# A change to a kernel

A Trainium2 kernel in Tile. Each change is traced through the code before it is run; then its result is given, and at the end why.

## The inputs

From the reference program:

~~~python
D_MODEL = 1024
BATCH = 1
SEQ = 256
DEPTH = 1
LRU_WIDTH = 1024
LRU_HEADS = 16
LRU_HEAD_DIM = LRU_WIDTH // LRU_HEADS
LRU_CONV = 4
LRU_C = 8.0
HYENA_WIDTH = 1024
HYENA_ORDER = 2
HYENA_CONV = 3
FILTER_EMB = 33
FILTER_BANDS = (FILTER_EMB - 1) // 2
FILTER_HIDDEN = 64
DECAY_FAST = 0.3
DECAY_SLOW = 1.5
DECAY_TARGET = 1e-2
N_BRANCHES = 2
IN_COLS = 2 * LRU_WIDTH + (HYENA_ORDER + 1) * HYENA_WIDTH + N_BRANCHES * D_MODEL
N_EXPERTS = 16
CAPACITY_FACTOR = 2
D_FF_EXPERT = 2 * D_MODEL
EPS = 1e-6
DEPTH_2 = 2
CHUNK = 64
N_MEM = 256
HEAD_DIM = 64
A_HEADS = 6
A_WIDTH = A_HEADS * HEAD_DIM
A_DECAY_LORA = 32
A_ICLR_LORA = 32
A_VRES_LORA = 32
A_GATE_LORA = 64
A_GN_EPS = 64e-5
A_PROJ = 3 * A_WIDTH + A_DECAY_LORA + A_ICLR_LORA + A_GATE_LORA
B_HEADS = 6
B_WIDTH = B_HEADS * HEAD_DIM
B_PREV_CHUNKS = 8
B_BAND = (B_PREV_CHUNKS + 1) * CHUNK
REL_MAX = 256
N_REL = CHUNK - 1 + REL_MAX + 1
C_GROUPS = 4
C_GROUP_DIM = 64
C_WIDTH = C_GROUPS * C_GROUP_DIM
X_HEADS = 4
def setup_inputs(seed=0):
    out = dict(first_inputs(seed))
    for name, value in second_inputs(seed + 1).items():
        if name != "x":
            out[name + "_2"] = value
    return out
def setup_inputs(seed=0):
    import zlib
    import numpy as np
    out = dict(_drawn_inputs(seed))
    spreads = {}
    factors = {'g_mix': 3.905,
     'lru_b_r': 8.0,
     'lru_b_i': 8.0,
     'conv_b_b': 8.0,
     'filt_b1': 5.806,
     'filt_b2': 2.816,
     'filt_freq': 8.0,
     'g_ffn': 3.399,
     'g_final': 4.459,
     'a_k_k_2': 8.0,
     'a_gn_b_2': 6.207,
     'b_q_gain_2': 5.756,
     'b_k_gain_2': 5.164,
     'norm_cross_2': 4.269,
     'norm_mem_2': 2.908,
     'x_q_gain_2': 4.378,
     'x_k_gain_2': 4.433}
    for name, (base, spread) in spreads.items():
        noise = np.random.default_rng([zlib.crc32(name.encode()), seed]).standard_normal(out[name].shape)
        drawn = base * np.exp(spread * noise) if base else spread * noise
        out[name] = __import__('jax').numpy.asarray(drawn.astype(out[name].dtype))
    for name, factor in factors.items():
        out[name] = (out[name] * factor).astype(out[name].dtype)
    return out
~~~

## The kernel

This version passes the check below. Parts that the changes do not touch are left out, as marked.

~~~python
import itertools
import math
from contextlib import ExitStack, contextmanager
import numpy as np
import concourse.bass as bass
import concourse.tile as tile
from concourse import mybir
from concourse.masks import make_identity
F32 = mybir.dt.float32
F32R = mybir.dt.float32r
BF16 = mybir.dt.bfloat16
AF = mybir.ActivationFunctionType
OP = mybir.AluOpType
PSUM = bass.MemoryType.PSUM
AX = mybir.AxisListType.X
P = 128
T = 256
D = 1024
KT = 8
CW = 2048
# ... lines 21 to 24 left out
def lay_A(w):
    K, N = w.shape
    return np.ascontiguousarray(
        w.reshape(K // 512, 4, 128, N // 512, 512).transpose(3, 0, 2, 1, 4)).reshape(-1, 128, CW)
# ... lines 29 to 36 left out
def filter_constants():
# ... lines 38 to 42 left out
    lo, hi = math.log(1e-2) / 1.5, math.log(1e-2) / 0.3
    deltas = np.abs(np.linspace(lo, hi, D, dtype=f32))
    decay = np.exp(-t * deltas[None, :]).astype(f32)
    return z, decay
# ... lines 47 to 53 left out
VEC1 = [("g_mix", 8), ("caw", 32), ("cab", 8), ("cbw", 72), ("cbb", 24), ("br", 16), ("bi", 16),
        ("lam", 16), ("fbias", 16), ("fb1", 1), ("fb2", 1), ("ff0", 1), ("ff1", 1), ("sgn", 1), ("g_ffn", 8),
# ... lines 56 to 97 left out
def pack(inputs):
    I = {k: np.asarray(v) for k, v in inputs.items()}
# ... lines 100 to 107 left out
    A["lru_w"] = np.ascontiguousarray(bd.transpose(1, 0, 2, 3, 4)).reshape(2, 128, CW)
    vec = {
# ... lines 110 to 115 left out
        "g_ffn": col(I["g_ffn"][0]), "g_final": col(I["g_final"]),
    }
    A["vec1"] = np.concatenate([vec[n] for n, _ in VEC1], axis=1)
    z, decay = filter_constants()
# ... lines 120 to 127 left out
    A["decay"] = np.ascontiguousarray(decay.reshape(128, 2, D))
    A["dft"] = dft_constants()
# ... lines 130 to 147 left out
    A["memT"] = np.ascontiguousarray(I["mem_2"][0].T.reshape(KT, 128, T).transpose(1, 0, 2)).reshape(128, CW)
# ... lines 149 to 166 left out
    full = np.where((ki // 64 <= qi // 64)[None, None], rel[:, :, idx], np.float32(-1e30))
# ... lines 168 to 172 left out
    for l in range(2):
        vec = {n: col(S(n)[l]) for n in ("norm_ffn1", "norm_mix", "norm_cross", "norm_mem", "norm_ffn2")}
        vec.update(mu=col(S("a_mu")[l][np.r_[1152:1280, 384:1152, 0:384]]), w0=col(S("a_w0")[l]), a0=col(S("a_a0")[l]), k_k=col(S("a_k_k")[l]),
# ... lines 176 to 181 left out
    A["w_gate"] = I["w_gate"][0].reshape(16, KT, 128, CW)
    A["w_up"] = I["w_up"][0].reshape(16, KT, 128, CW)
    A["w_down"] = np.ascontiguousarray(
        I["w_down"][0].reshape(16, 4, 4, 128, 2, 512).transpose(0, 2, 4, 3, 1, 5)).reshape(16, 4, 2, 128, CW)
    A["g_final"] = np.ascontiguousarray(np.broadcast_to(I["g_final"][None, :], (128, D)))
    return A
def run(g):
    for _ in g:
        pass
# ... lines 191 to 201 stand in the diff
        nc = s.nc
        pool = lambda n, b, **k: ctx.enter_context(tc.tile_pool(name=n, bufs=b, **k))
        s.const = pool("const", 1)
        s.ring = pool("ring", 4)
        s.spl = pool("spl", 3)
        s.sm = pool("sm", 2)
        s.t2 = pool("t2", 5)
        s.acc = pool("acc", 6, space=PSUM)
        s.tr = pool("tr", 2, space=PSUM)
        s.ident = s.const.tile([P, P], F32, name="ident")
        make_identity(nc, s.ident)
# ... lines 213 to 218 stand in the diff
        return s.t2.tile(shape, dt, name="tmp", tag="tmp")
    def bank(s, shape, name="acc"):
        return s.acc.tile(shape, F32, name=name, tag="acc")
    def trb(s, shape, name="trb"):
        return s.tr.tile(shape, F32, name=name, tag="tr")
    def load_vec(s, key, spec, pool=None):
# ... lines 225 to 229 left out
    def wload(s, ap, shape=None):
        t = s.ring.tile([P, CW], F32, name="wc", tag="ring")
# ... lines 232 to 234 left out
    def wload2(s, ap, n):
        t = s.ring.tile([P, CW], F32, name="wc", tag="ring")
        s.nc.sync.dma_start(t[:, :n], ap)
        return t[:, :n]
    def wsplit(s, w, eng=None):
        n = w.shape[1]
        h = s.spl.tile([P, 1024], F32R, name="wh")
        l = s.spl.tile([P, 1024], F32R, name="wl")
        s.nc.scalar.copy(h[:, :n], w)
# ... lines 244 to 250 left out
    def split2(s, src, h, l):
        s.nc.scalar.copy(h, src)
# ... lines 253 to 279 left out
    def rs_pow(s, ss, scale, eps, n):
        nc = s.nc
        ms = s.sm.tile([P, n], F32, name="ms", tag=f"ms{n}")
        nc.vector.tensor_scalar(ms, ss, scale, eps, op0=OP.mult, op1=OP.add)
        r = s.sm.tile([P, n], F32, name="rs", tag=f"rs{n}")
        s.powed = nc.gpsimd.tensor_tensor(r, ms, s.neghalf[:, :n], op=OP.pow)
        return r
    def to_T(s, src, g, h, l, kps=range(4)):
        nc = s.nc
        for kp in kps:
# ... lines 290 to 294 left out
            for j in range(2):
                k = 2 * kp + j
                a = nc.scalar.activation(h[:, k, :], ps[:, j, :], AF.Copy, scale=g(k))
# ... lines 298 to 300 left out
    def turn(s, g):
        s.hT = [s.late.tile([P, KT, T], F32R, name=n, tag=n) for n in ("hTh", "hTl")]
# ... lines 303 to 325 left out
    def lin_T_steps(s, ap, xT, evac, early=False):
        ps = s.bank([P, 2, T])
# ... lines 328 to 340 left out
    def braid(s, *gens):
        live = [[0, n, i, g] for i, (g, n) in enumerate(gens)]
        while live:
            e = min(live, key=lambda e: ((e[0] + 0.5) / e[1], e[2]))
            e[0] += 1
            if next(e[3], StopIteration) is StopIteration:
                live.remove(e)
    def lin_A_steps(s, aps, xT, kts, evac, cols=512):
        pss = [s.bank([P, cols], name=f"lA{t}") for t in range(2)]
        n = 0
        def halves():
# ... lines 352 to 357 left out
        for p in halves():
            h, l = [v.rearrange("p (k c) -> p k c", c=cols) for v in p]
            for i, (w, x) in enumerate(((h, xT[0]), (h, xT[1]), (l, xT[0]))):
                for kk in range(2):
                    for t in range(2):
                        s.nc.tensor.matmul(pss[t], x[:, n + kk, t * P:t * P + P], w[:, kk, :],
                                           start=n + kk + i == 0, stop=i == 2 and n + kk == kts - 1)
# ... lines 365 to 372 left out
        with s.tc.tile_pool(name="phmix", bufs=1) as s.sl:
# ... lines 374 to 376 left out
    def mixer(s):
        nc, A, vec = s.nc, s.A, s.nc.vector
        V, VS = s.V1 = s.load_vec("vec1", VEC1, s.sl)
        first = s.slot("X", "first", [P, 1472])
        fs, hid1, hid = first[:, 0:448], first[:64, 448:704], first[:, 704:960]
        dfwd = first[:, 960:1472].rearrange("p (i c) -> p i c", c=P)
        nc.scalar.dma_start(fs, A["filt_small"])
        for b in range(2):
# ... lines 385 to 396 stand in the diff
            a, k = s.tmp([n, T]), s.tmp([n, T])
            vec.tensor_scalar(a, ps[:n, :], b, f, op0=OP.add, op1=OP.mult)
            yield
            magic = 1.5 * 2.0 ** 23
            eng.tensor_scalar(k, a, float(1.0 / (2 * math.pi)), magic, op0=OP.mult, op1=OP.add)
            eng.tensor_scalar(k, k, -magic, None, op0=OP.add)
# ... lines 403 to 417 left out
        hn = s.slot("z", "hn", [P, 2, D])
        r = s.rstd_halves(s.x)
        next(sir1)
        for b in range(2):
            cs = slice(512 * b, 512 * b + 512)
            first = [nc.scalar.activation(hn[:, 0, cs], s.x[:, 0, cs], AF.Copy, scale=r[:, 0:1]),
                     vec.tensor_scalar(hn[:, 1, cs], s.x[:, 1, cs], r[:, 1:2], None, op0=OP.mult), s.powed]
        hT = (s.slot("hTh", "hTh", [P, KT, T], F32R), s.slot("hTl", "hTl", [P, KT, T], F32R))
        with after(first):
            next(sir1)
# ... lines 428 to 430 left out
            nc.sync.dma_start(dfwd, A["dft"][:, 0:4])
            nc.sync.dma_start(dft, A["dft"][:, 4:8])
        with after(first):
# ... lines 434 to 443 left out
            dr = [s.sl.tile([P, 4, P], F32R, name=f"dft{i}") for i in range(2)]
            s.split2(dfwd, *dr)
        def halves(q, xh, xl, out):
            pe, po = s.bank([P, 512]), s.bank([P, 512])
# ... lines 448 to 452 left out
            nc.scalar.copy(t, two)
            vec.tensor_tensor(out(0), one, t, op=OP.add)
            vec.tensor_tensor(out(1), one, t, op=OP.subtract)
        def spectrum(n, K, *sds):
            w3 = s.wload2(A["filt_w3"][n], 1024)
            if n == 0:
                nc.sync.dma_start(decay, A["decay"])
            w3h, w3l = s.wsplit(w3)
            def taps(q, b):
                cs = slice(512 * b, 512 * b + 512)
                sd = s.slot(sds[b], "sd", [P, 2, 2, 512], F32R)
                for rr in range(2):
                    ps = s.bank([P, 512])
                    s.mm3(ps, [v[:, rr, :] for v in hr[q]], (w3h[:, cs], w3l[:, cs]), True, True)
                    t = s.tmp([P, 512])
                    vec.tensor_tensor(t, ps, decay[:, rr, cs], op=OP.mult)
                    s.split2(t, sd[:, 0, rr, :], sd[:, 1, rr, :])
                return lambda: halves(q, sd[:, 0], sd[:, 1], lambda f: K[q][:, f, cs])
# ... lines 471 to 480 left out
        def conv(dst, taps, wname, ch0, b):
            nt = 24 if wname == "cbw" else 8
            def evac(ps):
                for c in range(2):
                    y, ch = dst[:, c, :], ch0 + c
                    for sh, i in taps:
                        if sh == 0:
                            nc.scalar.activation(y, ps[:, c, :], AF.Identity, bias=V(b, ch),
                                                 scale=V(wname, nt * i + ch))
                    for sh, i in taps:
# ... lines 491 to 494 left out
                        elif sh > 0:
# ... lines 496 to 503 left out
        def table(dst, src, fn):
            with after(lasts):
                i = nc.scalar.activation(dst, src, fn)
            return i
        def lru(d, xa, hA, slots, th=None):
            R, G = [s.slot(q, "lru", [P, KT, T]) for q in slots[:2]]
            lw = s.wload(A["lru_w"][d]).rearrange("p (g t c) -> p g t c", g=2, t=8)
            for j in range(4):
                for g, dst, bn in ((0, R, "br"), (1, G, "bi")):
                    ps = s.bank([P, 2, T])
                    for c in range(2):
                        nc.tensor.matmul(ps[:, c, :], lw[:, g, 2 * j + c, :], xa[:, 2 * j + c, :], start=True, stop=True)
# ... lines 516 to 518 left out
                nc.gpsimd.tensor_tensor(pair(G, j), pair(G, j), pair(xa, j), op=OP.mult)
                yield
            th = s.slot(slots[2], "lru", [P, KT, T]) if th is None else th
            for k in range(8):
                lasts.append(nc.scalar.activation(th[:, k, :], R[:, k, :], AF.Tanh, scale=sp[:, 8 * d + k:8 * d + k + 1]))
# ... lines 524 to 526 left out
            for k in range(8):
                with after(lasts):
                    exps.append(nc.scalar.activation(R[:, k, :], R[:, k, :], AF.Exp,
                                                     scale=sp2[:, 8 * d + k:8 * d + k + 1]))
# ... lines 531 to 533 left out
            st = 0 if d == 0 else T - 1
            Ms = [s.tmp([P, 2, T]) for _ in range(4)]
            for j, M in enumerate(Ms):
                vec.scalar_tensor_tensor(M, pair(R, j), 1.0, pair(th, j), op0=OP.add, op1=OP.mult)
                with after(exps):
                    lasts.append(nc.scalar.activation(pair(th, j), pair(th, j), AF.Sqrt))
            yield
            for j, M in enumerate(Ms):
                vec.tensor_scalar(M, M, -1.0, 1.0, op0=OP.mult, op1=OP.add)
                vec.scalar_tensor_tensor(pair(th, j), pair(R, j), 1.0, pair(th, j), op0=OP.add, op1=OP.mult)
                nc.gpsimd.memset(pair(th, j)[:, :, st:st + 1], 1.0)
                vec.tensor_tensor(pair(G, j), pair(G, j), pair(th, j), op=OP.mult)
                for k in (2 * j, 2 * j + 1):
                    if d == 0:
                        vec.tensor_tensor_scan(hA[:, k, :], M[:, k % 2, :], G[:, k, :], 0.0, op0=OP.mult, op1=OP.add)
# ... lines 549 to 551 left out
                if d == 1:
                    nc.gpsimd.tensor_tensor(pair(hA, j), pair(hA, j), pair(th, j), op=OP.add)
                yield
        def forward(z, K, us, sds):
            def turn(b):
                sd = s.slot(sds[b], "sd", [P, 2, 2, 512], F32R)
                for rr in range(2):
# ... lines 559 to 561 left out
                    nc.scalar.copy(sd[:, 0, rr, :], ps)
                    vec.tensor_tensor(sd[:, 1, rr, :], ps, sd[:, 0, rr, :].bitcast(F32), op=OP.subtract)
                return sd
            sd = turn(0)
            yield
            for b in range(2):
                cs = slice(512 * b, 512 * b + 512)
                U = s.slot(us, "U", [P, 4, 512])
                for q in range(2):
                    halves(q, sd[:, 0], sd[:, 1], lambda f: U[:, 2 * q + f, :])
                    yield
                if b == 0:
                    sd = turn(1)
                    yield
                Y = []
                for f in range(2):
                    ur, ui, kr, ki = U[:, f, :], U[:, 2 + f, :], K[0][:, f, cs], K[1][:, f, cs]
# ... lines 579 to 593 left out
        def backward(n, j, z, K, xg):
            ps = s.bank([P, 2, 2, P])
            for c in range(2):
                ks = slice((2 * j + c) * P, (2 * j + c + 1) * P)
                for rr in range(2):
                    for q in range(2):
                        nc.tensor.matmul(ps[:, c, rr, :], K[q][:, rr, ks], dft[:, 2 * q + rr, :],
# ... lines 601 to 610 left out
        K = [s.slot(f"K{q}", f"K{q}", [P, 2, D]) for q in range(2)]
        z = s.slot("z", "z", [P, KT, T])
        with after(first):
            lam = VS("lam")
            e, q1, q2, pl, sp, sp2 = [s.sm.tile([P, 16], F32, name=f"sv{i}", bufs=1) for i in range(6)]
            vec.scalar_tensor_tensor(e, lam, -1.0, lam, op0=OP.mult, op1=OP.max)
            with after(sins):
                nc.scalar.activation(e, e, AF.Exp, scale=-1.0)
# ... lines 619 to 623 left out
            for kk in (15, 13, 11, 9, 7, 5, 3, 1):
                nc.gpsimd.tensor_tensor(pl, pl, q2, op=OP.mult)
                nc.gpsimd.tensor_scalar(pl, pl, 1.0 / kk, None, op0=OP.add)
# ... lines 627 to 631 left out
            def zx():
                yield from proj([chunk(4 + j) for j in range(4)], hT,
                                lambda j: conv(pair(z, j), tapb, "cbw", 2 * j, "cbb"))
                yield from proj([chunk(j) for j in range(4)], hT,
                                lambda j: conv(pair(xa, j), tapa, "caw", 2 * j, "cab"))
            xa = s.slot("xa", "xa", [P, KT, T])
            zx = zx()
            for _ in range(LEAD):
                next(zx)
            s.braid((zx, 16 - LEAD), (spectrum(0, K, "sd", "L1"), 5))
        hA = s.slot("hA", "hA", [P, KT, T])
        scan0 = lru(0, xa, hA, ("L0", "L1"), hA)
        xg = s.slot("X", "xg", [P, KT, T])
# ... lines 645 to 647 left out
        def scan_a():
            for _ in range(8):
                next(scan0)
                yield
        s.braid((forward(z, K, "U", ("sd", "sd")), 12), (scan_a(), 8), (gate_in(0, xg), 8))
# ... lines 653 to 658 left out
        xg1 = s.slot("U", "xg", [P, KT, T])
        s.braid((back(0, xg), 4), (scan0, 5), (gate_in(1, xg1), 8))
        xg = xg1
        ga = s.slot("X", "ga", [P, KT, T])
        def gates(dst, c0, fn):
            return proj([chunk(c0 + j) for j in range(4)], hT,
                        lambda j: lambda ps: gts.append(table(pair(dst, j), ps, fn)))
        gts = []
        def gates_a():
            yield from gates(ga, 20, AF.Sigmoid)
            lasts.extend(gts)
        scan1 = lru(1, xa, hA, ("L0", "L1", "K1"))
        def scan_b():
            for _ in range(6):
                next(scan1)
                yield
        s.braid((gates_a(), 8), (scan_b(), 6))
        ha = (s.slot("sd", "hAh", [P, KT, T], F32R), s.slot("xa", "hAl", [P, KT, T], F32R))
        def gate_a(j):
            def evac(ps):
                g = s.tmp([P, 2, T])
                gts.append(table(g, ps, AF.Gelu_apprx_tanh))
                vec.tensor_tensor(pair(hA, j), pair(hA, j), g, op=OP.mult)
                s.split2(pair(hA, j), pair(ha[0], j), pair(ha[1], j))
            return evac
        gate_a = proj([chunk(16 + j) for j in range(4)], hT, gate_a)
        for g in (scan1, scan1, gate_a, scan1, scan1) + (gate_a, gate_a, scan1) * 3:
            next(g, None)
        run(gate_a)
        K = [s.slot(f"K{q}", f"K{q}", [P, 2, D]) for q in range(2)]
        m = s.slot("hA", "m", [P, KT, T])
        s.braid((proj([("w_a_out", j) for j in range(4)], ha,
                      lambda j: lambda ps: vec.tensor_tensor(pair(m, j), ps, pair(ga, j), op=OP.mult)), 8),
                (spectrum(1, K, "L0", "L1"), 5))
        gb = s.slot("X", "gb", [P, KT, T])
        lasts[:] = gts
        gate_b = gates(gb, 24, AF.Sigmoid)
        def most():
            for _ in range(6):
                next(gate_b)
                yield
        s.braid((forward(z, K, "decay", ("L0", "L1")), 12), (most(), 6))
        zz = (s.slot("sd", "zh", [P, KT, T], F32R), s.slot("xa", "zl", [P, KT, T], F32R))
        s.braid((gate_b, 2), (back(1, xg, zz), 4))
        mm = (s.slot("K0", "mh", [P, KT, T], F32R), s.slot("K1", "ml", [P, KT, T], F32R))
# ... lines 704 to 711 left out
        def w_o(b):
            def evac(t, ps):
                xv = s.x[:, t, 512 * b:512 * b + 512]
                vec.tensor_tensor(xv, xv, ps, op=OP.add)
            return s.lin_A_steps(None, mm, 8, evac)
        run(w_o(0))
# ... lines 718 to 728 stand in the diff
        s.gw = s.slot("hsd11", "gw", [P, KT, 16], tag="hsd11")
        nc.gpsimd.tensor_tensor(s.gw, wr, s.V1[1]("g_ffn").unsqueeze(2).to_broadcast([P, KT, 16]), op=OP.mult)
# ... lines 731 to 737 stand in the diff
            ps = s.trb([P, 2, T])
            for j in range(2):
                k = 2 * kp + j
                for t in range(2):
                    nc.tensor.transpose(ps[:, j, t * P:(t + 1) * P], s.x[:, t, k * P:(k + 1) * P], s.ident)
            nc.scalar.copy(s.xT[:, 2 * kp, :], ps[:, 0, :])
            nc.vector.tensor_copy(s.xT[:, 2 * kp + 1, :], ps[:, 1, :])
        for k in range(4 * b, 4 * b + 4):
            nc.tensor.matmul(s.logits, s.gw[:, k, :], s.xT[:, k, :], start=k == 0, stop=k == KT - 1)
    def moe(s):
# ... lines 748 to 761 stand in the diff
            for c in range(2):
                nc.sync.dma_start(ts[c], ap[:, 1024 * c:1024 * c + 1024])
            return lambda j: ts[j // 2][:, 512 * (j % 2):512 * (j % 2) + 512]
        iota = s.slot("hsd00", "iota", [P, C], tag="hsd00")
        nc.gpsimd.iota(iota, pattern=[[1, C]], base=1, channel_multiplier=0,
# ... lines 767 to 775 stand in the diff
            nc.tensor.transpose(pl[:, t, :], lg[:, t * P:(t + 1) * P], s.ident[:E, :E])
        mx = s.sm.tile([P, 2], F32, name="mx", bufs=1)
        nc.vector.tensor_reduce(mx, pl, axis=AX, op=OP.max, negate=True)
        nc.vector.tensor_tensor(mx, mx, r, op=OP.mult)
        aff = s.slot("hsd01", "aff", [P, 2, E], tag="hsd01")
        sm = s.sm.tile([P, 2], F32, name="smx", bufs=1)
        for t in range(2):
            nc.scalar.activation(aff[:, t, :], pl[:, t, :], AF.Exp, scale=r[:, t:t + 1], bias=mx[:, t:t + 1],
# ... lines 784 to 787 left out
        pa = s.trb([E, T])
        for t in range(2):
            nc.tensor.transpose(pa[:, t * P:(t + 1) * P], aff[:, t, :], s.ident)
        at = s.slot("hsd10", "affT", [E, T], tag="hsd10")
        nc.scalar.copy(at, pa)
        wk = s.tmp([E, T])
        m8 = s.sm.tile([E, 8], F32, name="m8", bufs=1)
# ... lines 795 to 799 left out
        gt, eq, cum = s.tmp([E, T]), s.tmp([E, T]), s.tmp([E, T])
        cnt = s.sm.tile([E, 1], F32, name="cnt", bufs=1)
        nc.vector.tensor_scalar(gt, at, thr, 0.0, op0=OP.is_gt, op1=OP.add, accum_out=cnt)
        nc.vector.tensor_scalar(eq, at, thr, None, op0=OP.is_equal)
        ones = s.slot("hsd11", "ones16", [E, T], tag="hsd11")
        nc.gpsimd.memset(ones, 1.0)
        nc.vector.tensor_tensor_scan(cum, ones, eq, cnt, op0=OP.mult, op1=OP.add)
        nc.vector.scalar_tensor_tensor(eq, cum, float(C), eq, op0=OP.is_le, op1=OP.mult)
        nc.vector.tensor_tensor_scan(cum, gt, eq, 0.0, op0=OP.add, op1=OP.add)
        nc.vector.tensor_tensor(gt, gt, eq, op=OP.add)
        nc.vector.tensor_tensor(cum, cum, gt, op=OP.mult)
        pslot = s.trb([P, 2, E])
        for t in range(2):
# ... lines 813 to 834 stand in the diff
        for e in range(E):
            es = slice(e % 4 * C, (e % 4 + 1) * C)
            pg, pu = s.bank([P, 512]), s.bank([P, 512])
            for k in range(KT):
# ... lines 839 to 848 stand in the diff
                nc.gpsimd.tensor_copy(rep, wt[:, t, e, :].unsqueeze(1).to_broadcast([P, 4, C]))
# ... lines 850 to 857 stand in the diff
            ph = s.trb([P, 4, P])
            for t in range(4):
                nc.tensor.transpose(ph[:, t, :], h[:, t * P:(t + 1) * P], s.ident)
            ht = s.tmp([P, 4, P])
            nc.vector.tensor_copy(ht, ph)
            py = [s.bank([P, 512]), s.bank([P, 512])]
            for b in range(2):
                for t in range(4):
                    c = wload(A["w_down"][e, t, b])
# ... lines 867 to 872 stand in the diff
                nc.scalar.copy(ye, py[b])
                for t in range(2):
                    ps = s.bank([P, 512])
                    nc.tensor.matmul(ps, sc[:, t * P:(t + 1) * P], ye, start=True, stop=True)
                    nc.vector.tensor_tensor(s.x[:, t, cs], s.x[:, t, cs], ps, op=OP.add)
    def ffn(s, l, which, then, first=False):
        nc, A = s.nc, s.A
        with s.tc.tile_pool(name=f"ph{which}{l}", bufs=1) as ph:
# ... lines 881 to 883 left out
            def finish(f0, n, hs):
                for a in range(0, n, 2):
# ... lines 886 to 891 left out
                    nc.scalar.copy(hid[0][:, f:f + 2, :], ps)
                    nc.vector.tensor_tensor(hid[1][:, f:f + 2, :], ps, hid[0][:, f:f + 2, :].bitcast(F32),
                                            op=OP.subtract)
            for i in range(5):
                g = {}
                hs = {}
                def ev_gate(t, ps):
                    g[t] = s.tmp([P, 512])
                    nc.scalar.activation(g[t], ps, AF.Silu, scale=r[:, t:t + 1])
# ... lines 901 to 904 left out
                if i == 0:
                    next(gate)
                    next(gate)
                    r = s.rstd_halves(s.x)
                    if first:
# ... lines 910 to 914 left out
                        nc.scalar.activation(s.x[:, 0, :], s.x[:, 0, :], AF.Copy, scale=r1[:, 0:1])
# ... lines 916 to 924 left out
            def ev_last(t, ps):
                hs[t] = s.tmp([P, 256])
                nc.scalar.activation(hs[t], ps[:, 0:256], AF.Silu, scale=r[:, t:t + 1])
# ... lines 928 to 938 left out
    def lead(s, steps, n, then):
        for _ in range(n):
            next(steps)
        if then:
            turn = s.turn(then)
            next(turn)
# ... lines 945 to 951 left out
    def weave(s, lead, fill, n, *gens):
        gens = list(gens)
        while gens:
            for g in list(gens) if lead <= 0 else gens[:1]:
                if next(g, StopIteration) is StopIteration:
                    gens.remove(g)
            lead -= 1
            for _ in range(n):
                next(fill, None)
    def mix_(s, l):
        nc, A, ph, vec, C2 = s.nc, s.A, s.ph, s.nc.vector, s.C2
        V, VS = s.V2[l]
# ... lines 964 to 971 left out
        om = s.sm.tile([P, 10], F32, name="om", bufs=1)
        vec.tensor_scalar(om, VS("mu"), -1.0, 1.0, op0=OP.mult, op1=OP.add)
        X, Kk, Vv, R = pa[:, 0], pa[:, 1:4], pa[:, 4:7], pa[:, 7:10]
        def feat(j):
            def evac(ps):
                raw = s.tmp([P, 2, T])
                vec.tensor_tensor(raw, ps, rsb2, op=OP.mult)
                for c in range(2):
                    i = 2 * j + c
                    y = pa[:, i, :]
                    nc.scalar.activation(y, raw[:, c, :], AF.Copy, scale=om[:, i:i + 1])
# ... lines 983 to 986 left out
        next(first)
        r = s.rstd_halves(s.x)
        pb = s.trb([P, T])
        for t in range(2):
            nc.tensor.transpose(pb[:, t * P:(t + 1) * P], r[:, t:t + 1].to_broadcast([P, P]), s.ident)
        rsb = ph.tile([P, T], F32, name="rsb")
        nc.scalar.copy(rsb, pb)
        rsb2 = rsb.unsqueeze(1).to_broadcast([P, 2, T])
# ... lines 995 to 1011 left out
        def ev_qk(i):
            def evac(t, ps):
                nc.scalar.activation(qkn[:, i, t, :], ps, AF.Copy, scale=r[:, t:t + 1])
                sq = s.tmp([P, 384])
                nc.scalar.activation(sq, ps, AF.Square, scale=r[:, t:t + 1])
                vec.tensor_reduce(ss[:, i, t, :], sq.rearrange("p (h d) -> p h d", h=6), axis=AX, op=OP.add)
                vec.tensor_scalar(qms[:, i, t, :], ss[:, i, t, :], 1.0 / 64, 1e-6, op0=OP.mult, op1=OP.add)
                nc.gpsimd.tensor_tensor(qrs[:, i, t, :], qms[:, i, t, :], s.neghalf[:, :6], op=OP.pow)
            return evac
        def ev_v(t, ps):
            nc.scalar.activation(v3[:, t, :], ps, AF.Copy, scale=r[:, t:t + 1])
        qkv = itertools.chain(*[s.lin_A_steps([qk[2 * i], qk[2 * i + 1]], hT, 8, f, cols=384)
                                for i, f in enumerate((ev_qk(0), ev_qk(1), ev_v))])
        def early(i):
            for _ in range(EARLY[i]):
                next(qkv)
# ... lines 1028 to 1051 left out
        nc.gpsimd.tensor_tensor(rs[:, :, 0:6], ms, s.neghalf[:, :12].rearrange("p (a b) -> p a b", a=2), op=OP.pow)
# ... lines 1053 to 1065 left out
        nc.scalar.copy(rsT, pt)
        if l == 0:
            vec.tensor_copy(s.vfirst, Vv)
        else:
# ... lines 1070 to 1076 left out
            nc.scalar.copy(vd, ps)
# ... lines 1078 to 1096 left out
        nc.scalar.activation(flat(e1), flat(cl), AF.Exp)
        nc.scalar.activation(flat(e3), flat(e3), AF.Exp)
        nc.scalar.activation(flat(e2), flat(cl), AF.Exp, scale=-1.0)
        for p in range(2):
            hp = slice(64 * p, 64 * p + 64)
            vec.scalar_tensor_tensor(AR[hp, :, :, p, 0, :], ch(kn)[hp], -1.0, ch(e3)[hp], op0=OP.mult, op1=OP.mult)
            nc.gpsimd.tensor_tensor(AR[hp, :, :, p, 1, :], ch(R)[hp], ch(e1)[hp], op=OP.mult)
        nc.gpsimd.tensor_tensor(flat(a), flat(kn), flat(a), op=OP.mult)
        rk = [s.tmp([P, T]) for q in range(3)]
        for q in range(3):
            vec.scalar_tensor_tensor(rk[q], R[:, q, :], V("r_k", q), Kk[:, q, :], op0=OP.mult, op1=OP.mult)
# ... lines 1108 to 1110 left out
        for t in range(2):
# ... lines 1112 to 1115 left out
            nc.scalar.copy(UV[0:64, 2 * t], pv[0:64])
# ... lines 1117 to 1131 left out
        for _ in range(8 - sum(EARLY)):
            next(qkv)
        BKt = ph.tile([P, 3, 4, P], F32, name="BKt")
        for q in range(3):
# ... lines 1136 to 1138 left out
            nc.scalar.copy(BKt[:, q], ps)
        O = ph.tile([P, 6, 4, P], F32, name="Om", tag="O")
        for q in range(3):
            for cp in range(2):
                ps = s.bank([P, 2, 2, P])
# ... lines 1144 to 1147 left out
                vec.tensor_tensor(O[:, 2 * q:2 * q + 2, 2 * cp:2 * cp + 2, :].rearrange("p h c n -> p c h n"), ps,
                                  C2("mask").unsqueeze(1).unsqueeze(1).to_broadcast([P, 2, 2, P]), op=OP.mult)
        run(qkv)
        s.mem_parts(l)
        yh, yl = [s.late.tile([P, KT, T], F32R, name=n, tag=n) for n in ("hTh", "hTl")]
        ps = s.bank([P, 2, T])
        for ti in range(2):
            nc.tensor.matmul(ps[:, ti, :], pool_w[:, ti, :], pooled[:, ti, :], start=True, stop=True)
        for ti in range(2):
            nc.scalar.activation(yh[:, ti, :], ps[:, ti, :], AF.Copy, scale=V("pscale", ti))
# ... lines 1158 to 1164 left out
        for n in s.chunks(ph, V, O, UV, W64, akv, AR, BKt, eC, bn, g, yh, yl):
            for _ in range(n):
                next(fill)
        next(fill, None)
        run(rest)
    def w_out(s, l, yh, yl):
        nc = s.nc
        wo = s.A["w_out_2"][l]
        pss = [[s.bank([P, 512]) for t in range(2)] for b in range(2)]
        def part(w, a):
            return [v.rearrange("p (k c) -> p k c", c=512) for v in s.wsplit(w[:, 1024 * a:1024 * a + 1024])]
        def mms(b, hl, kk, n):
            for t in range(2):
                sl = slice(t * P, (t + 1) * P)
                s.mm3(pss[b][t], (yh[:, n, sl], yl[:, n, sl]), (hl[0][:, kk, :], hl[1][:, kk, :]), n == 0, n == 7)
        ws = [s.wload(wo[2 * b]) for b in range(2)]
        for a in range(2):
            for b in range(2):
                hl = part(ws[b], a)
                for kk in range(2):
                    mms(b, hl, kk, 2 * a + kk)
# ... lines 1186 to 1193 left out
        for b in range(2):
            hl = part(ws[b], 1)
            for kk in range(2):
                mms(b, hl, kk, 6 + kk)
# ... lines 1198 to 1200 left out
    def inverse(s, ph, O, UV, W64, akv):
        nc, vec, C2 = s.nc, s.nc.vector, s.C2
        ck = lambda gi, cp: 2 * cp + (1 if gi < 2 else 0)
        G = 6
# ... lines 1205 to 1208 left out
        for gi in range(4):
# ... lines 1210 to 1212 left out
            (nc.scalar.copy if gi % 2 else vec.tensor_copy)(dst, o)
        def prod(lhs, rhs):
            ps = s.bank([P, G, 32])
# ... lines 1216 to 1222 left out
        i32 = C2("i32").unsqueeze(1).to_broadcast([P, G, 32])
        lev = lambda i, n: C2("lev")[:, 32 * i:32 * i + 32].unsqueeze(1).to_broadcast([P, n, 32])
# ... lines 1225 to 1230 left out
        for cp in range(2):
            pk = s.bank([P, 6, 64])
# ... lines 1233 to 1236 left out
            nc.scalar.copy(akv[:, cp], pk)
            yield
        for i in range(1, 5):
            for j in range(2):
# ... lines 1241 to 1244 left out
                nc.scalar.copy(Z32[j], pz)
# ... lines 1246 to 1251 left out
        pz = s.bank([P, 12, 32])
# ... lines 1253 to 1258 left out
        for b in range(2):
            r0, r1 = slice(64 * b, 64 * b + 32), slice(64 * b + 32, 64 * b + 64)
            for j in range(2):
                it = slice(G * j, G * j + G)
                nc.scalar.copy(Z32[j][r1], pz[r1, it])
                nc.scalar.copy(W64[r0, it, 1 - b, 0:32], W32[j][r0])
                vec.tensor_copy(W64[r1, it, 1 - b, 32:64], W32[j][r1])
        yield
        pw = s.bank([P, 12, 32])
# ... lines 1268 to 1276 left out
    def chunks(s, ph, V, O, UV, W64, akv, AR, BKt, eC, bn, g, yh, yl):
# ... lines 1278 to 1282 left out
        for c in range(4):
# ... lines 1284 to 1300 left out
            py = s.bank([P, 6, 64])
            pm = s.bank([P, 3, 64])
# ... lines 1303 to 1316 left out
            nc.scalar.copy(y[yb, c // 2], py[yb])
            if c % 2:
# ... lines 1319 to 1322 left out
                vec.tensor_tensor(yt, yt, mean.unsqueeze(2).to_broadcast([P, 6, 64]), op=OP.subtract)
# ... lines 1324 to 1328 left out
                vec.tensor_tensor(yt, yt, rs.unsqueeze(2).to_broadcast([P, 6, 64]), op=OP.mult)
            yield 0 if c < 3 else 2
        for q in range(3):
# ... lines 1332 to 1336 left out
            nc.scalar.activation(o, ps, AF.Identity, bias=V("gn_b", q), scale=V("gn_g", q))
# ... lines 1338 to 1340 left out
    def attention(s, ph, l, qkn, rs, v3, yh, yl):
# ... lines 1342 to 1346 left out
        for t in range(2):
            for i, gn, f in ((0, "qg", 0.125), (1, "kg", 1.0)):
                ts = slice(t * P, (t + 1) * P)
                b = qkn[:, i, t, :].rearrange("p (h d) -> p h d", h=6)
                vec.tensor_tensor(b, b, rs[:, i, t, :].unsqueeze(2).to_broadcast([P, 6, 64]), op=OP.mult)
# ... lines 1352 to 1359 left out
        for t in range(2):
# ... lines 1361 to 1364 left out
            for hs in ((0, 2, 4), (1, 3, 5)) if t == 0 else ((0, 2), (1, 3), (4,), (5,)):
                sel = slice(hs[0], hs[-1] + 1, 2)
                ps = s.bank([P, len(hs), nk])
# ... lines 1368 to 1373 left out
                for h in hs:
                    nc.scalar.activation(S[:, h, :], S[:, h, :], AF.Exp, bias=mx[:, h:h + 1], accum_out=sm[:, h:h + 1])
                yield
            sums.append(sm)
        for t in range(2):
# ... lines 1379 to 1384 left out
            for kt in range(t + 1):
                for h0 in (0, 3):
# ... lines 1387 to 1389 left out
                    nc.scalar.copy(PT[:, kt, h0:h0 + 3, :], ps)
                yield
            ps = s.bank([P, 3, P])
# ... lines 1393 to 1398 left out
            nc.scalar.copy(yh[:, 2:5, ts], ps)
            vec.tensor_tensor(yl[:, 2:5, ts], ps, yh[:, 2:5, ts].bitcast(F32), op=OP.subtract)
            yield
    def pooling(s, ph, u):
# ... lines 1403 to 1407 left out
        al, hi = slice(0, P), slice(64, P)
        two = slice(0, 2)
        add(s1, u, 1, al, two)
        add(s2, s1, 2, hi, 0)
        add(s2, s1, 2, al, 1)
        add(s1, s2, 4, al, 1)
        add(s2, s1, 8, hi, 1)
        inv = s.C2("inv").rearrange("p (k t) -> p k t", k=2)
        lo = slice(0, 64)
        for pr, src in ((lo, s1), (hi, s2)):
# ... lines 1418 to 1424 left out
    def mem_parts(s, l):
        nc, V = s.nc, s.V2[l][0]
        h, lo = [s.ring.tile([P, KT, T], F32R, name="mT", tag="ring") for _ in range(2)]
        for k in range(KT):
# ... lines 1429 to 1431 left out
            nc.scalar.activation(h[:, k, :], raw[:, k % 2, :], AF.Copy, scale=V("norm_mem", k))
            nc.vector.scalar_tensor_tensor(lo[:, k, :], raw[:, k % 2, :], V("norm_mem", k), h[:, k, :].bitcast(F32),
                                           op0=OP.mult, op1=OP.subtract)
        s.mT = h, lo
    def fine(s, aps, xT, evac):
        pss = [s.bank([P, 512], name=f"lA{t}") for t in range(2)]
        for n in range(0, KT, 2):
            if n % 4 == 0:
                w = s.wload(aps[n // 4])
            h, l = [v.rearrange("p (k c) -> p k c", c=512) for v in s.wsplit(w[:, 512 * n % CW:512 * n % CW + 1024])]
            for i, (w_, x) in enumerate(((h, xT[0]), (h, xT[1]), (l, xT[0]))):
                for kk in range(2):
                    for t in range(2):
                        s.nc.tensor.matmul(pss[t], x[:, n + kk, t * P:t * P + P], w_[:, kk, :],
                                           start=n + kk + i == 0, stop=i == 2 and n + kk == KT - 1)
# ... lines 1447 to 1467 left out
    def head_evac(s, r, ss, ns):
        def evac(t, ps):
            s.nc.scalar.activation(ns[t], ps, AF.Copy, scale=r[:, t:t + 1])
            for j in range(2):
                junk = s.tmp([P, 256], BF16)
                s.nc.scalar.activation(junk, ps[:, 256 * j:256 * j + 256], AF.Square, scale=r[:, t:t + 1],
                                       accum_out=ss[:, t, j:j + 1])
        return evac
    def memory(s, l):
        w = s.A["x_wkv"][l]
        norms = []
        for b in range(3):
# ... lines 1480 to 1483 left out
            for n in norms:
                next(n)
                for _ in range(NL):
                    next(steps)
# ... lines 1488 to 1491 left out
    def values(s, l, b, dst):
        w = s.A["x_wkv"][l]
        yield from s.fine([w[4 + 2 * b], w[5 + 2 * b]], s.mT,
                          lambda t, ps: s.nc.scalar.activation(dst[:, t, :], ps, AF.Copy, scale=s.rm[:, t:t + 1]))
    def cross(s, l, then):
        nc, A, vec = s.nc, s.A, s.nc.vector
        with s.tc.tile_pool(name=f"phx{l}", bufs=1) as ph:
            V, VS = s.V2[l]
# ... lines 1500 to 1505 left out
            for b in range(2):
# ... lines 1507 to 1509 left out
                next(steps)
                if b == 0:
                    r = s.rstd_halves(s.x)
                for n in norms:
                    next(steps)
# ... lines 1515 to 1519 left out
            next(n)
            for _ in range(3):
                next(fill)
# ... lines 1523 to 1525 left out
            for t in range(2):
# ... lines 1527 to 1530 left out
                for hh in range(2):
                    ps = s.bank([P, 2, T])
# ... lines 1533 to 1618 left out
~~~

## The check

Each version is built for the chip and then run in the instruction-level simulator with its race detector on. The run must end, and the outputs must be finite and agree with the reference within bounds. A version can fail by a data race, a semaphore race, a deadlock, NaN or inf, wrong values, a read of memory that it has not written, or a refusal by the build. The simulator fills memory that was never written with NaN and refuses most reads of bytes that still belong to an earlier tile. Tile gives a tile its slot at its first write; tiles of one tag take their slots in the order in which the code first writes them, while other ready work may be reordered; a deadlock over slots is found when the kernel is built. The race detector takes semaphore waits and drains, with what follows from them, as order. Queue order serves between TensorE's matmuls and transposes, except in the row-tile case below; on another engine it does not order a compute instruction's write after an earlier compute instruction's read, whatever the distance. It also counts as data races, when nothing orders them, two engines on one PSUM bank and 32-partition quadrant, reads included; two matmuls from different row tiles of one tiling mode into one bank and quadrant; and two Pool instructions in which different Q7 cores both read or both write the same 16 partitions, the cores being counted from each operand's start partition. A wait on an engine's compute instruction covers its earlier compute instructions. Most reads of SBUF or PSUM bytes last written under another tensor's name are refused, padding included.

## Change 1, to the kernel above

~~~diff
--- before.py
+++ after.py
@@ -191,11 +191,10 @@
 AHEAD = 2
 LEAD = 5
 POOLED = [*range(1, 8), 13, 15, *range(20, 28)]
-RING2 = ["hTh", "hTl", "L0", "L1", "decay", "U", "z", "xa", "R", None, None, None, None, "sd"]
+RING2 = ["hTh", "hTl", "L0", "L1", "decay", "U", "z", "xa", "R", *["ring"] * 4, "hA", *["spl"] * 3, "sd"]
 NF = 3
 NL = 6
 EARLY = [0, 0, 0, 1]
-RING1 = range(9, 13)
 class Net:
     def __init__(s, ctx, tc, A):
         s.tc, s.nc, s.A, s.ctx = tc, tc.nc, A, ctx
@@ -213,6 +212,12 @@
         s.neghalf = s.const.tile([P, 16], F32, name="neghalf")
         nc.gpsimd.memset(s.neghalf, -0.5)
         s.x = s.const.tile([P, 2, D], F32, name="x")
+    @contextmanager
+    def after(s, insts):
+        with ExitStack() as st:
+            for i in insts:
+                st.enter_context(s.tc.issue_after(i.ins))
+            yield
     def slot(s, i, name, shape, dt=F32, tag=None):
         return s.sl.tile(shape, dt, name=name, tag=tag or f"s{i}")
     def tmp(s, shape, dt=F32):
@@ -385,12 +390,7 @@
             nc.sync.dma_start(s.x[:, :, 512 * b:512 * b + 512], A["x"][:, :, 512 * b:512 * b + 512])
         dft = s.sl.tile([P, 4, P], F32, name="dft")
         decay = s.slot("decay", "decay", [P, 2, D])
-        @contextmanager
-        def after(insts):
-            with ExitStack() as st:
-                for i in insts:
-                    st.enter_context(s.tc.issue_after(i.ins))
-                yield
+        after = s.after
         def siren(lhsT, rhs, n, b, f, o, eng):
             ps = s.trb([P, T])
             nc.tensor.matmul(ps[:n, :], lhsT, rhs, start=True, stop=True)
@@ -718,11 +718,11 @@
         last = w_o(1)
         for _ in range(3):
             next(last)
-        s.router_start()
+        s.router_start(gts)
         s.router_half(0)
         run(last)
         s.router_half(1)
-    def router_start(s):
+    def router_start(s, tables):
         nc = s.nc
         wr = s.slot("hsd10", "wr", [P, KT, 16], tag="hsd10")
         nc.scalar.dma_start(wr, s.A["w_router"])
@@ -731,7 +731,8 @@
         s.xT = s.slot("sd", "xT", [P, KT, T])
         s.logits = s.bank([16, T])
         warm = s.sm.tile([1, 1], F32, name="warm", bufs=1)
-        nc.scalar.activation(warm, s.neghalf[0:1, 0:1], AF.Exp)
+        with s.after(tables):
+            nc.scalar.activation(warm, s.neghalf[0:1, 0:1], AF.Exp)
     def router_half(s, b):
         nc = s.nc
         for kp in (2 * b, 2 * b + 1):
@@ -748,14 +749,13 @@
         nc, A = s.nc, s.A
         E, C = 16, 32
         loads = itertools.count()
-        s.spare = False
         V, VS = s.V1
         def wload(ap):
-            i = next(loads) % 17 if s.spare else -1
-            if i < 14:
-                t = s.ring.tile([P, CW], F32, name="wc", tag="ring") if i in RING1 else \
-                    s.slot(RING2[i] if s.spare else "hA", "wc", [P, CW])
-                s.spare = True
+            i = next(loads)
+            n = len(RING2)
+            where = "K1" if i == n else RING2[(i - (i > n)) % n]
+            if where != "spl":
+                t = s.ring.tile([P, CW], F32, name="wc", tag="ring") if where == "ring" else s.slot(where, "wc", [P, CW])
                 nc.sync.dma_start(t, ap)
                 return lambda j: t[:, 512 * j:512 * j + 512]
             ts = [s.spl.tile([P, 1024], F32, name="wc", tag=n) for n in ("wh", "wl")]
@@ -767,9 +767,10 @@
                        allow_small_or_imprecise_dtypes=True)
         r = s.rstd_halves(s.x)
         lg = s.tmp([E, T])
-        nc.scalar.copy(lg, s.logits)
+        lgc = nc.scalar.copy(lg, s.logits)
         xs = s.slot("X", "xs", [P, 2, D])
-        nc.scalar.activation(xs[:, 0, :], s.x[:, 0, :], AF.Copy, scale=r[:, 0:1])
+        with s.after([lgc]):
+            nc.scalar.activation(xs[:, 0, :], s.x[:, 0, :], AF.Copy, scale=r[:, 0:1])
         nc.vector.tensor_scalar(xs[:, 1, :], s.x[:, 1, :], r[:, 1:2], None, op0=OP.mult)
         pl = s.trb([P, 2, E])
         for t in range(2):
@@ -813,22 +814,32 @@
             nc.tensor.transpose(pslot[:, t, :], cum[:, t * P:(t + 1) * P], s.ident[:E, :E])
         ohwt = s.slot("K0", "ohwt", [P, 2, 2, E, C])
         oh, wt = ohwt[:, 0], ohwt[:, 1]
-        for t in range(2):
-            nc.vector.tensor_tensor(oh[:, t], pslot[:, t, :].unsqueeze(2).to_broadcast([P, E, C]),
-                                    iota.unsqueeze(1).to_broadcast([P, E, C]), op=OP.is_equal)
-        xes = [s.slot(q, "xe", [P, 2, KT, 4 * C]) for q in ("K1", "hA")]
-        xe = [xes[g // 2][:, g % 2] for g in range(4)]
-        def gather(g, halves=(0, 1)):
-            for kk in halves:
-                ps = s.bank([P, 4, 4 * C])
-                for k in range(4):
-                    for t in range(2):
-                        nc.tensor.matmul(ps[:, k, :], xs[:, t, (4 * kk + k) * P:(4 * kk + k + 1) * P],
-                                         oh[:, t, 4 * g:4 * g + 4].rearrange("p e c -> p (e c)"),
-                                         start=t == 0, stop=t == 1)
-                nc.vector.tensor_tensor(xe[g][:, 4 * kk:4 * kk + 4, :], ps,
-                                        VS("g_ffn", 4 * kk, 4 * kk + 4).unsqueeze(2).to_broadcast([P, 4, 4 * C]), op=OP.mult)
-        gather(0, [0])
+        def onehot(g):
+            for t in range(2):
+                nc.vector.tensor_tensor(oh[:, t, 4 * g:4 * g + 4],
+                                        pslot[:, t, 4 * g:4 * g + 4].unsqueeze(2).to_broadcast([P, 4, C]),
+                                        iota.unsqueeze(1).to_broadcast([P, 4, C]), op=OP.is_equal)
+        onehot(0)
+        xe = {}
+        def gather(g, kk, lo, hi):
+            if (g, kk) not in xe:
+                if g == 1 and kk == 0:
+                    both = s.slot("K1", "xe", [P, 2, 2, 4, 4 * C])
+                    xe.update({(i, j): both[:, i - 1, j] for i in (1, 2) for j in range(2)})
+                elif g in (0, 3):
+                    xe[g, kk] = s.slot("", "xe", [P, 4, 4 * C], tag=("dft", "dft0")[kk])
+            n = hi - lo
+            ps = s.bank([P, 4, n * C])
+            for k in range(4):
+                for t in range(2):
+                    nc.tensor.matmul(ps[:, k, :], xs[:, t, (4 * kk + k) * P:(4 * kk + k + 1) * P],
+                                     oh[:, t, 4 * g + lo:4 * g + hi].rearrange("p e c -> p (e c)"),
+                                     start=t == 0, stop=t == 1)
+            nc.vector.tensor_tensor(xe[g, kk][:, :, lo * C:hi * C], ps,
+                                    VS("g_ffn", 4 * kk, 4 * kk + 4).unsqueeze(2).to_broadcast([P, 4, n * C]), op=OP.mult)
+        gather(0, 0, 0, 1)
+        for g in range(1, 4):
+            onehot(g)
         for t in range(2):
             nc.gpsimd.tensor_tensor(wt[:, t], oh[:, t], aff[:, t, :].unsqueeze(2).to_broadcast([P, E, C]),
                                     op=OP.mult)
@@ -839,10 +850,13 @@
                 for w, ps in (("w_gate", pg), ("w_up", pu)):
                     c = wload(A[w][e, k])
                     for j in range(4):
-                        nc.tensor.matmul(ps[32 * j:32 * j + 32, :], xe[e // 4][:, k, es],
+                        nc.tensor.matmul(ps[32 * j:32 * j + 32, :], xe[e // 4, k // 4][:, k % 4, es],
                                          c(j), start=k == 0, stop=k == KT - 1)
-                if k == 3 and e == 0:
-                    gather(0, [1])
+                if e == 0 and k == 3:
+                    gather(0, 1, 0, 1)
+            if e == 0:
+                for kk in range(2):
+                    gather(0, kk, 1, 4)
             pp = s.trb([P, T])
             for t in range(2):
                 rep = s.tmp([P, 4, C])
@@ -850,8 +864,6 @@
                 nc.tensor.transpose(pp[:, t * P:(t + 1) * P], rep.rearrange("p j c -> p (j c)"), s.ident)
             sc = s.tmp([P, T])
             nc.scalar.copy(sc, pp)
-            if e % 4 == 0 and e < 12:
-                gather(e // 4 + 1)
             h = s.tmp([P, 512])
             nc.scalar.activation(h, pg, AF.Silu)
             nc.vector.tensor_tensor(h, h, pu, op=OP.mult)
@@ -867,6 +879,9 @@
                     for j in range(4):
                         nc.tensor.matmul(py[b][32 * j:32 * j + 32, :], ht[:, t, 32 * j:32 * j + 32], c(j),
                                          start=t == 0, stop=t == 3)
+            if e % 4 == 0 and e < 12:
+                for kk in range(2):
+                    gather(e // 4 + 1, kk, 0, 4)
             for b in range(2):
                 cs = slice(512 * b, 512 * b + 512)
                 ye = s.tmp([P, 512])
~~~

### Trace

1. Hunks in order.
 - `RING2` grows from 14 entries to 18 (ring four times, "hA", three "spl", "sd"), and `RING1` goes.
 - `after` becomes a method of `Net`, and `mixer` aliases it.
 - `router_start(gts)` orders the `warm` activation after the gate activations.
 - `wload` gets a new index rule with "K1" once. `s.spare` goes.
 - `lgc` is ordered before the scalar half of `xs`.
 - `oh` is built four experts at a time. `xe` moves to tags "dft", "dft0" and "sK1", and `gather` takes `kk, lo, hi`.
 - The expert loop changes its `xe` indexing and the places where it gathers.

2. Index rule. `where = "K1" if i == n else RING2[(i - (i > n)) % n]`, n = 18. Counting the list: 9 + 4 + 1 + 3 + 1 = 18. Loads 0 to 8 go to the nine slots, 9 to 12 to ring (4 bufs), 13 to hA, 14 to 16 to spl (3 bufs in each of wh and wl), 17 to sd and 18 to K1. Load 19 gives (19-1)%18 = 0, hTh. The last load is 16*24-1 = 383, giving 382%18 = 4, "decay". Every index is in range, and K1 is used by exactly one load.

3. Does load 18 collide with an `xe` in K1? Expert 0 uses 16 loads for gate and up (0 to 15) and 8 for down (16 to 23). Load 18 is w_down with b=0, t=2. `both = s.slot("K1", "xe", ...)` is made in `gather(1, 0, 0, 4)`, called after both b loops of e=0, so its first write follows load 18's last matmul in code order. The tag order is ml, wc, xe, and the earlier `ml` is last read by the `w_o` matmuls, also before. No cyclic slot wait results: the DVE write waits for matmuls that need nothing from `gather(1)`.

4. Does hA still hold needed data when load 13 writes it? Its previous tile is `m`, from the mixer. `mm` and `w_o` follow, and the expert weights come after `run(last)`. The new code no longer puts `xe` there. Size: [P, 2048] fp32 = 8192 bytes, and `m` is 8*256*4 = 8192. For "sd", the previous tile is `s.xT`, read by the logits matmuls before `lgc`. Tile makes the release wait on all accessors, so the DMA follows them.

5. Sizes of the moved `xe`. `both` is 2*2*4*128*4 = 8192 bytes, the size of K1's [P, 2, D]. Each `xe[0, kk]` is 4*128*4 = 2048 bytes. `dft` is [P, 4, P] = 2048, and `dft0` is the same shape in F32R. Is "dft0" truly the tag of `dr[0]`? It is made in a comprehension with `name=f"dft{i}"`. The six `sv{i}` tiles are made the same way with bufs=1 and some of them live together, which could only build if the name supplies the tag. So the tags are shared and no bytes are added.

6. Are `dft` and `dr[0]` dead by then? The `dft` tile is read in `backward`, last by `back(1, xg, zz)`, and `dr` by `halves`, last in `forward` and `spectrum` of the second order. Both come before `moe`. The F32R dtype belongs to the old tile; the new one is F32, as are the `wc` operands of the matmul.

7. Write before read for expert 0. `gather(0, 0, 0, 1)` writes columns 0:32 of `xe[0, 0]`. At e=0, k=0..3 the stationary operand is `xe[0, 0][:, k % 4, 0:32]`, which is written. After k=3, `gather(0, 1, 0, 1)` makes and writes `xe[0, 1]`, and k=4 reads it. The dictionary key exists when k=4 looks it up.

8. Expert 1 reads es = 32:64. After the k loop of e=0, `gather(0, kk, 1, 4)` writes 32:128 for both kk. The key is already present, so no second tile is taken. Experts 1, 2 and 3 are covered. The write does not overlap columns 0:32, which expert 0 reads.

9. Later groups. At e=0, `gather(1, kk, 0, 4)` fills `both[:, 0, kk]`, read by e=4..7. At e=4, `gather(2, ...)` finds (2,0) and (2,1) already in `xe` and fills `both[:, 1, kk]`, read by e=8..11, disjoint from the half in use. At e=8, `gather(3, ...)` takes new tiles in "dft" and "dft0"; their prior tiles were last read at e=3. At e=12 the guard `e < 12` stops. Group 3 is read by e=12..15. All 16 experts find data of their own group.

10. PSUM of `gather`. Widths are 4*32*4 = 512 bytes, 4*96*4 = 1536 and 4*128*4 = 2048, each within one bank. Per k, t=0 has start and t=1 has stop. The Trainium skill's PSUM page says a first matmul clears the bits of the whole bank but not the data, and each k group ends before the next begins, so no open sum is lost. The open `pg` and `pu` groups sit in other banks, since live tiles never share one.

11. Could six acc banks deadlock? At the k=3 gather the live ones are pg, pu and one more. After w_down at e=0, pg and pu are released by the Silu and the multiply by `pu`, both coded earlier. py holds two and the two gathers need at most two, each drained by a DVE multiply that depends on its matmuls and on the slot of its `xe`. The later `ps` banks wait for nothing cyclic. The tmp sequence (rep, rep, sc, h, ht, ye, ye) is unchanged, as `gather` takes no tmp.

12. `onehot`. Output `oh[:, t, 4g:4g+4]` is [P, 4, 32]; the inputs are one PSUM and one SBUF operand, legal for VectorE. `pslot` is last read in `onehot(3)`, before the first `s.trb` of the expert loop. The `wt` multiply on Pool reads all of `oh[:, t]` after the four onehots in code; the dependence is tracked. The matmuls of `gather(0, 0, 0, 1)` read only experts 0:1, written by `onehot(0)`.

13. `after`. As a method it still takes a list and enters `s.tc.issue_after(i.ins)` for each; `contextmanager` and `ExitStack` are imported. `gts` lives in `mixer` and holds Scalar activations returned by `table`. Does `warm` feed any of them? No, so no cycle forms. `lgc` does not read `xs`, so the edge from `lgc` to `xs[:, 0]` has no return path. That `nc.scalar.copy` returns an object with `.ins`, as `activation` does, is the only unprinted assumption.

14. Weighing. The riskiest new access is the K1 pair: load 18 by DMA, then `both`. It closes because the first write of `both` is coded after the w_down loops of e=0. The next is the reuse of "dft" and "dft0" at e=8, closed by the last read of group 0 at e=3. No step leads to a fault. The forecast is that the version builds and agrees with the reference; what doubt remains concerns lines left out.

Verdict before the run: it passes the check (chance of passing: 88 in 100).

### Result

The version passed the check.

## Why change 1 passed

A near version deadlocked:

~~~text
DeadlockException: Deadlock detected!
Tile om_13666 (needed by I-13667, InstTensorScalarPtr from kernel.py::988) is waiting for a slot of tag 'om' (without tag= or offset=, a tile's tag is its name) of pool 'sm' (bufs=1); all of that tag's slots are held by om_8175.
Tile wc_3795 (needed by I-3796, InstDMACopy from kernel.py::759) is waiting for a slot of tag 'sK1' of pool 'phmix' (bufs=1); all of that tag's slots are held by xe_3748.
Tile wc_3933 (needed by I-3934, InstDMACopy from kernel.py::759) is waiting for a slot of tag 'shTh' of pool 'phmix' (bufs=1); all of that tag's slots are held by wc_3801.
[cut]
~~~

From that version to this one:

~~~diff
--- before.py
+++ after.py
@@ -865,7 +865,4 @@
             sc = s.tmp([P, T])
             nc.scalar.copy(sc, pp)
-            if e % 4 == 0 and e < 12:
-                for kk in range(2):
-                    gather(e // 4 + 1, kk, 0, 4)
             h = s.tmp([P, 512])
             nc.scalar.activation(h, pg, AF.Silu)
@@ -883,4 +880,7 @@
                         nc.tensor.matmul(py[b][32 * j:32 * j + 32, :], ht[:, t, 32 * j:32 * j + 32], c(j),
                                          start=t == 0, stop=t == 3)
+            if e % 4 == 0 and e < 12:
+                for kk in range(2):
+                    gather(e // 4 + 1, kk, 0, 4)
             for b in range(2):
                 cs = slice(512 * b, 512 * b + 512)
~~~

`K1` serves two owners in `moe`. `where = "K1" if i == n` gives load 18 to tag `sK1`. With n = 18 and 16 gate and up loads for e=0, that load is `w_down` at b=0, t=2. `gather(1, 0, 0, 4)` then takes the same tag for `both`, which serves e=4 to e=11. The tag has one slot, and its tiles are first written in code order. The call under `if e % 4 == 0 and e < 12` now stands after the `w_down` loops, so load 18 comes first. Its last matmul needs nothing from `both`, and the slot then passes on.

The near version made the same call after `nc.scalar.copy(sc, pp)`, before `w_down`. There `xe` took the slot first. Load 18 had to wait for readers at e=4 to e=11, while expert 0 itself could not finish without load 18. The message names this pair: `wc_3795` waits for `sK1`, held by `xe_3748`. The wait of `wc_3933` for `shTh`, held by `wc_3801`, is likely load 37 behind load 19, and the `om` wait likely follows from the stalled `moe`.

The deciding rule is slot order within a tag, stated by the check; the message shows what follows when `both` comes first in that order. The gathers that stand before expert 0's `w_down` are all of group 0, and their `xe` tiles take only `dft` and `dft0`, which no weight load uses.

The trace in hindsight. The forecast was right. Step 3 decided it: load 18 is coded before `both`, and its matmuls need nothing from `gather(1)`. That is the order whose reverse deadlocked in the near version. Step 2's recount holds: 18 entries, 384 loads, the last at 382 % 18 = 4, "decay".

Step 11 leaves out the banks at `gather(0, kk, 1, 4)`: `pg`, `pu` and two more make four of six, so its finding stands.

Step 5 inferred that a name serves as tag; the message says so outright. Step 6 rested partly on left-out lines of `backward` and `halves`, and step 13 on `nc.scalar.copy` returning an object with `.ins`; the pass settles both for the build and simulator. On a chip it was not run.

To carry over. When a weight ring borrows a one-slot tag once and a long-lived tile also takes that tag, compute the index of the borrowing load. Then check that it is coded before the long-lived tile's first write or after its last reader, since in between the load can wait on readers that need it.
